# A change to a kernel

A Trainium2 kernel in Tile for eight cores. Each change is traced through the code before it is run; then its result is given, and at the end why.

## The inputs

From the reference program:

~~~python
D_MODEL = 2048
BATCH = 1
SEQ = 256
DEPTH = 2
N_A_LAYERS = DEPTH // 2
N_B_LAYERS = DEPTH - N_A_LAYERS
N_META = 16
D_FF = 4 * D_MODEL
GDN_HEAD_DIM = 128
GDN_QK_HEADS = D_MODEL // 128
GDN_V_HEADS = 2 * GDN_QK_HEADS
GDN_QK_DIM = GDN_QK_HEADS * GDN_HEAD_DIM
GDN_V_DIM = GDN_V_HEADS * GDN_HEAD_DIM
GDN_CONV_DIM = 2 * GDN_QK_DIM + GDN_V_DIM
GDN_IN_DIM = GDN_CONV_DIM + GDN_V_DIM + 2 * GDN_V_HEADS
GDN_CONV_K = 4
CHUNK = 64
DIFF_HEADS = D_MODEL // 256
DIFF_QK_DIM = 128
DIFF_V_DIM = 2 * DIFF_QK_DIM
DIFF_Q_DIM = DIFF_HEADS * 2 * DIFF_QK_DIM
DIFF_KV_DIM = DIFF_Q_DIM + DIFF_HEADS * DIFF_V_DIM
ROT_DIM = DIFF_QK_DIM // 4
ROPE_THETA = 500000.0
Q_BLOCK = 128
EPS = 1e-6
kernel_name = 'yoco_gdn_diffattn_hybrid'
_drawn_inputs = setup_float32
def setup_float32(seed: int = 0) -> dict:
    key = jax.random.key(0)
    ks = jax.random.split(key, 17)
    f32 = jnp.float32
    def dense(k, shape, fan_in):
        return jax.random.normal(k, shape, f32) * fan_in ** -0.5
    def gain(k, shape):
        return 1.0 + 0.05 * jax.random.normal(k, shape, f32)
    x = jax.random.normal(ks[0], (BATCH, SEQ, D_MODEL), f32)
    meta_tokens = jax.random.normal(ks[1], (N_META, D_MODEL), f32)
    norm_gains = gain(ks[2], (DEPTH, 4, D_MODEL))
    mlp_w_up = dense(ks[3], (DEPTH, D_MODEL, D_FF), D_MODEL)
    mlp_w_down = dense(ks[4], (DEPTH, D_FF, D_MODEL), D_FF)
    gdn_w_in = dense(ks[5], (N_A_LAYERS, D_MODEL, GDN_IN_DIM), D_MODEL)
    gdn_conv_w = dense(ks[6], (N_A_LAYERS, GDN_CONV_K, GDN_CONV_DIM), GDN_CONV_K)
    gdn_a_log = jnp.log(jax.random.uniform(ks[7], (N_A_LAYERS, GDN_V_HEADS), f32, 1.0, 16.0))
    dt = jnp.exp(jax.random.uniform(ks[8], (N_A_LAYERS, GDN_V_HEADS), f32,
                                    math.log(1e-3), math.log(1e-1)))
    gdn_dt_bias = dt + jnp.log(-jnp.expm1(-dt))
    gdn_o_norm = gain(ks[9], (N_A_LAYERS, GDN_HEAD_DIM))
    gdn_w_out = dense(ks[10], (N_A_LAYERS, GDN_V_DIM, D_MODEL), GDN_V_DIM)
    kv_norm = gain(ks[11], (D_MODEL,))
    w_kv = dense(ks[12], (D_MODEL, DIFF_KV_DIM), D_MODEL)
    diff_w_q = dense(ks[13], (N_B_LAYERS, D_MODEL, DIFF_Q_DIM), D_MODEL)
    diff_lambda = 0.1 * jax.random.normal(ks[14], (N_B_LAYERS, 4, DIFF_QK_DIM), f32)
    diff_subln = gain(ks[15], (N_B_LAYERS, DIFF_V_DIM))
    diff_w_o = dense(ks[16], (N_B_LAYERS, DIFF_HEADS * DIFF_V_DIM, D_MODEL), DIFF_HEADS * DIFF_V_DIM)
    return {'x': x, 'meta_tokens': meta_tokens, 'norm_gains': norm_gains,
            'mlp_w_up': mlp_w_up, 'mlp_w_down': mlp_w_down,
            'gdn_w_in': gdn_w_in, 'gdn_conv_w': gdn_conv_w, 'gdn_a_log': gdn_a_log,
            'gdn_dt_bias': gdn_dt_bias, 'gdn_o_norm': gdn_o_norm, 'gdn_w_out': gdn_w_out,
            'kv_norm': kv_norm, 'w_kv': w_kv, 'diff_w_q': diff_w_q, 'diff_lambda': diff_lambda,
            'diff_subln': diff_subln, 'diff_w_o': diff_w_o}
def setup_float32(seed=0):
    import zlib
    import numpy as np
    out = dict(_drawn_inputs(seed))
    spreads = {}
    factors = {'diff_lambda': 14.21}
    for name, (base, spread) in spreads.items():
        noise = np.random.default_rng([zlib.crc32(name.encode()), seed]).standard_normal(out[name].shape)
        drawn = base * np.exp(spread * noise) if base else spread * noise
        out[name] = __import__('jax').numpy.asarray(drawn.astype(out[name].dtype))
    for name, factor in factors.items():
        out[name] = (out[name] * factor).astype(out[name].dtype)
    return out
def setup_inputs():
    return {k: jnp.asarray(v).astype(jnp.bfloat16) for k, v in setup_float32(0).items()}
~~~

## The kernel

This version passes the check below. Parts that the changes do not touch are left out, as marked.

~~~python
import math
import ml_dtypes
import numpy as np
import concourse.bass as bass
from concourse import mybir
BF = mybir.dt.bfloat16
F32 = mybir.dt.float32
ALU = mybir.AluOpType
ACTF = mybir.ActivationFunctionType
AX = mybir.AxisListType
ALL8 = ("core_a", "core_b", "hbm")
GROUPS = [list(range(8))]
D = 2048
KT = 16
EPS = 1e-6
NEG = -1e30
LAMBDA_INIT = 0.8 - 0.6 * math.exp(-0.3)
NMETA = 16
LTOT = 272
RING = 37
def input_shard_spec():
    return {
        "mlp_w_up": (None, None, ALL8),
        "mlp_w_down": (None, ALL8, None),
        "gdn_w_out": (None, ALL8, None),
        "gdn_a_log": (None, ALL8),
        "gdn_dt_bias": (None, ALL8),
        "diff_w_q": (None, None, ALL8),
        "diff_w_o": (None, ALL8, None),
    }
def _slot_positions(s):
    if s == 0:
        return np.array([p for r in range(8) for p in [2 * r, 2 * r + 1] + [16 + 16 * r + j for j in range(16)]])
    return np.arange(144, 272)
# ... lines 35 to 63 left out
    names.append([k for k in t if k not in names[0] + names[1]])
# ... lines 65 to 73 left out
    rope = []
# ... lines 75 to 78 left out
    rope = np.concatenate(rope, 1).astype(np.float32)
    return big, off, rope
def kernel(tc, ins, outs):
    nc = tc.nc
    out = outs[0]
    V, A, G, T, SY = nc.vector, nc.scalar, nc.gpsimd, nc.tensor, nc.sync
    big, off, rope_np = _tables()
    big_d = [nc.inline_tensor(b, name="ctab%d" % i) for i, b in enumerate(big)]
    rope_d = nc.inline_tensor(rope_np, name="rtab")
    pid = nc.sync.partition_id()
    import contextlib
    es = contextlib.ExitStack()
    with es:
        P = es.enter_context(tc.sbuf_pool(name="per", bufs=1))
        W = es.enter_context(tc.sbuf_pool(name="wring", bufs=RING))
        S2 = es.enter_context(tc.sbuf_pool(name="scr", bufs=2))
        PM = es.enter_context(tc.psum_pool(name="pmm", bufs=3))
        PG = es.enter_context(tc.psum_pool(name="pg", bufs=5))
        PN = PG
        def st(shape, dt, name):
            return P.tile(shape, dt, name=name)
        SHARE = {
# ... lines 101 to 103 left out
            "xxt": "c3", "nsq": "c3",
            "gr": "c4",
            "osq": "c7", "sg0": "c7", "vT": "c7", "ar": "c7",
            "otg": "c8", "sg1": "c8", "asq": "c8",
            "orr": "c9", "l2sq": "c9", "l2r": "c9", "aw": "c9",
        }
        def sc(shape, dt, tag):
            if tag not in SHARE:
                return S2.tile(shape, dt, name=tag, tag=tag)
            w = 576 if dt == BF else 288
            t = S2.tile([128, w], dt, name=tag, tag=SHARE[tag])
            n = int(np.prod(shape[1:]))
            v = t[0 : shape[0], 0:n]
            return v if len(shape) == 2 else v.rearrange("p (a b) -> p a b", a=shape[1])
        def bank(pool, shape, dt=F32):
            tag = pool.name if hasattr(pool, "name") and isinstance(pool.name, str) else "b"
            t = pool.tile([128, 512] if dt == F32 else [128, 1024], dt, name="bank_%s" % ("f" if dt == F32 else "h"), tag="bank")
            return t
        def pview(pool, p, dims, dt=F32):
            t = bank(pool, None, dt)
            n = int(np.prod(dims))
            v = t[0:p, 0:n]
            if len(dims) == 2:
                return v.rearrange("p (a b) -> p a b", a=dims[0])
            if len(dims) == 3:
                return v.rearrange("p (a b c) -> p a b c", a=dims[0], b=dims[1])
            return v
        def bc(ap, axis, n):
            shape = list(ap.shape)
            shape.insert(axis, n)
            return ap.unsqueeze(axis).to_broadcast(shape)
        rr = [0]
        def evac(o, i):
            rr[0] += 1
            if rr[0] % 2:
                A.copy(o, i)
            else:
                V.tensor_copy(o, i)
# ... lines 142 to 145 left out
        def rsqrt(o, i, e=0, scale=1.0):
            p = o.shape[0]
            shape = list(o.shape)
            n = int(np.prod(shape[1:]))
            t = S2.tile([128, 512], F32, name="lnt", tag="lnt")[0:p, 0:n]
            if len(shape) == 3:
                t = t.rearrange("p (a b) -> p a b", a=shape[1])
            A.activation(t, i, ACTF.Ln, bias=epsc[0:p, e : e + 1], scale=scale)
            A.activation(o, t, ACTF.Exp, scale=-0.5)
        xin = ins["x"]
        meta = ins["meta_tokens"]
        CH = [(0, 16), (16, 128), (144, 128)]
        def wraw():
            return W.tile([128, 1024], BF, name="wu", tag="wu")
        ct = [st([128, b.shape[1]], BF, "ct%d" % i) for i, b in enumerate(big)]
        x_t = []
        for src in (xin[0, 0:128, :], meta[:, :], xin[0, 128:256, :]):
            n = src.shape[0]
            hs_ = [wraw(), wraw()]
            for i in range(2):
                SY.dma_start(out=hs_[i][0:n, :], in_=src[:, i * 1024 : i * 1024 + 1024])
            if not x_t:
                SY.dma_start(out=ct[0][:], in_=big_d[0][:, :])
            x_t.append(hs_)
        x_t = [x_t[1], x_t[0], x_t[2]]
        def C(name, p=128, n=None):
            i, o, w = off[name]
            return ct[i][0:p, o : o + (w if n is None else n)]
        rows1 = st([128, 128], BF, "rows1")
        rows2 = st([1, 128], BF, "rows2")
        rows3 = st([32, 128], BF, "rows3")
        cw = ins["gdn_conv_w"]
        G.dma_start(out=rows1[:], in_=ins["norm_gains"].rearrange("l g (k f) -> (l g k) f", f=128))
        G.dma_start(out=rows2[0:1, :], in_=ins["gdn_o_norm"][:, :])
        albc = st([128, 4], BF, "albc")
        dtbc = st([128, 4], BF, "dtbc")
        G.dma_start(out=albc[:], in_=ins["gdn_a_log"][0, :].partition_broadcast(128))
        G.dma_start(out=dtbc[:], in_=ins["gdn_dt_bias"][0, :].partition_broadcast(128))
        rope = st([32, 544], F32, "rope")
        lamt = st([128, 512], BF, "lamt")
        win = ins["gdn_w_in"]
        wba = st([128, KT, 8], BF, "wba")
        def wunit(src):
            t = W.tile([128, 1024], BF, name="wu", tag="wu")
            a = src.shape[1]
            SY.dma_start(out=t[:].rearrange("p (a b) -> p a b", a=a), in_=src)
            return t
        def wcols256(w2d, c0):
            units = []
            for u in range(4):
                src = w2d[u * 512 : (u + 1) * 512, c0].rearrange("(k p) c -> p k c", p=128)
                units.append(wunit(src))
            return lambda k, j: units[k // 4][:, (k % 4) * 256 + j * 128 : (k % 4) * 256 + j * 128 + 128]
        def transpose_rows(rows, n, name):
            ps = pview(PN, 128, [n], BF)
            T.transpose(ps, rows[0:n, :], C("ident", n, n))
            o = st([128, n], F32, name)
            V.tensor_copy(o[:], ps)
            return o
        qk_w = [wcols256(win[0], bass.ds(pid * 256 + 0, 256))]
        cvr = wraw()[0:4, :]
        r0 = 0
        for base, per in ((0, 256), (2048, 256), (4096, 512)):
            SY.dma_start(out=cvr[:, r0 : r0 + per], in_=cw[0, :, bass.ds(pid * per + base, per)])
            r0 += per
        SY.dma_start(out=ct[1][:], in_=big_d[1][:, :])
        for j, base in ((0, 12288), (4, 12320)):
            SY.dma_start(
                out=wba[:, :, j : j + 4],
                in_=win[0, :, bass.ds(pid * 4 + base, 4)].rearrange("(k p) c -> p k c", p=128),
            )
        qk_w.append(wcols256(win[0], bass.ds(pid * 256 + 2048, 256)))
        gt = transpose_rows(rows1, 128, "gt")
        g2 = transpose_rows(rows2, 1, "g2")
        def gain(l, g):
            o = (l * 4 + g) * 16
            return gt[:, o : o + 16]
        onh = g2[:, 0:1]
        def conv_tap(tile, tap):
            return cvh[:, tile, tap : tap + 1]
        dg = {}
        def make_diag(i):
            dg[i] = S2.tile([128, 2, 4, 128], BF, name="dg", tag=("mact0", "mact1", "recv0_0", "recv0_1")[i], bufs=1)
            for j in range(2):
                for tap in range(4):
                    V.tensor_scalar(dg[i][:, j, tap, :], C("ident"), conv_tap(2 * i + j, tap), None, ALU.mult)
        def silu(o, i, n):
            e = sc([128, 2, 144], F32, "sg0")[:, :, 0:n]
            A.activation(e, i, ACTF.Exp, scale=-1.0)
            V.tensor_scalar(e, e, 1e15, None, ALU.min)
            A.activation(e, e, ACTF.Ln, bias=1.0)
            sg = sc([128, 2, 144], BF, "sg1")[:, :, 0:n]
            A.activation(sg, e, ACTF.Exp, scale=-1.0)
            V.tensor_tensor(o, i, sg, ALU.mult)
        hnS = [
            S2.tile([128, KT, 144], BF, name="hnA", tag="hx0", bufs=1),
            S2.tile([128, KT, 128], BF, name="hnB", tag="hx1", bufs=1),
        ]
        for ci in (1, 0, 2):
            c0, n = CH[ci]
            hn0, h0 = (hnS[1], 0) if ci == 2 else (hnS[0], c0)
            xt = x_t[ci]
            ss = sc([128, 2], F32, "ss")
            xs = [wraw(), wraw()]
            A.activation(xs[0][0:n, :], xt[0][0:n, :], ACTF.Square, accum_out=ss[0:n, 0:1])
            V.scalar_tensor_tensor(xs[1][0:n, :], xt[1][0:n, :], 1.0, xt[1][0:n, :], ALU.mult, ALU.mult, accum_out=ss[0:n, 1:2])
            rs = sc([128, 1], F32, "rs")
            V.tensor_tensor(rs[0:n], ss[0:n, 0:1], ss[0:n, 1:2], ALU.add)
            rsqrt(rs[0:n], rs[0:n], scale=1.0 / D)
            for i in range(2):
                V.tensor_scalar(xs[i][0:n, :], xt[i][0:n, :], rs[0:n], None, ALU.mult)
            for q in range(4):
                ps = pview(PG, 128, [4, n], BF)
                for k in range(4):
                    kk = q * 4 + k
                    T.transpose(ps[:, k, :], xs[kk // 8][0:n, (kk % 8) * 128 : (kk % 8) * 128 + 128], C("ident", n, n))
                if q % 2 == 0 or n < 128:
                    V.tensor_tensor(hn0[:, q * 4 : q * 4 + 4, h0 : h0 + n], ps, bc(gain(0, 0)[:, q * 4 : q * 4 + 4], 2, n), ALU.mult)
                else:
                    for k in range(4):
# ... lines 266 to 268 left out
        for t in range(8):
            T.transpose(cvp[:, t, :], cvr[:, t * 128 : t * 128 + 128], C("ident", 4, 4))
        cvh = st([128, 8, 4], F32, "cvh")
        V.tensor_copy(cvh[:], cvp)
        ba = pview(PN, 128, [3, 8])
        for ci, c0 in enumerate((0, 16, 144)):
# ... lines 275 to 277 left out
        A.activation(th[:], ba[:, :, 0:4], ACTF.Exp, scale=-1.0)
        V.tensor_scalar(th[:], th[:], 1e30, 1.0, ALU.min, ALU.add)
        V.reciprocal(th[:], th[:])
        nbeta = st([128, 3, 4], F32, "nbeta")
        V.tensor_scalar(nbeta[:], th[:], -1.0, None, ALU.mult)
        aa = st([128, 3, 4], F32, "aa")
        V.tensor_tensor(aa[:], ba[:, :, 4:8], bc(dtbc[:], 1, 3), ALU.add)
        ab = st([128, 3, 4], F32, "ab")
        V.scalar_tensor_tensor(ab[:], aa[:], -1.0, aa[:], ALU.mult, ALU.min)
# ... lines 287 to 290 left out
        V.tensor_scalar(aa[:], aa[:], 0.0, None, ALU.max)
        V.tensor_tensor(aa[:], aa[:], ab[:], ALU.add)
        V.tensor_tensor(aa[:], aa[:], bc(ea[:], 1, 3), ALU.mult)
        ghl = st([128, 2, 3, 4], BF, "ghl")
        V.tensor_scalar(ghl[:, 0], aa[:], -1.0, None, ALU.mult)
        V.scalar_tensor_tensor(ghl[:, 1], aa[:], -1.0, ghl[:, 0], ALU.mult, ALU.subtract)
        STR = [(0, 144, 18, [0, 1]), (144, 128, 16, [2])]
        pc = st([128, 8, 3 + LTOT], BF, "pc")
# ... lines 299 to 301 left out
        gz = [st([128, 4, 144], BF, "gzA"), st([128, 4, 128], BF, "gzB")]
        def proj(s, w, ti):
            s0, n = STR[s][0], STR[s][1]
            ps = pview(PM, 128, [2, n])
            for j in range(2):
                for k in range(KT):
                    T.matmul(ps[:, j, :], w(k, j), hnS[s][:, k, :], start=(k == 0), stop=(k == KT - 1))
            return ps
        def conv(s, w, ti):
            s0, n = STR[s][0], STR[s][1]
            ps = proj(s, w, ti)
            A.copy(pc[:, ti : ti + 2, 3 + s0 : 3 + s0 + n], ps)
            cp = pview(PG, 128, [2, n])
            for j in range(2):
                for tap in range(4):
                    T.matmul(cp[:, j, :], dg[ti // 2][:, j, tap, :], pc[:, ti + j, s0 + tap : s0 + tap + n], start=(tap == 0), stop=(tap == 3))
            silu(sl[s][:, ti : ti + 2, :], cp, n)
        def l2(s, ti):
            n = STR[s][1]
            isq = ti == 0
            src = sl[s][:, ti : ti + 2, :]
            sq = sc([128, 2, 144], BF, "l2sq")
            A.activation(sq[:, :, 0:n], src, ACTF.Square)
            ps = pview(PG, 128, [2, n])
            T.matmul(ps, C("o128" if isq else "one"), sq[:, :, 0:n], start=True, stop=True)
            r = sc([128, 2, 144], BF, "l2r")
            rsqrt(r[:, :, 0:n], ps, 1 if isq else 0)
            V.tensor_tensor(kqn[s][:, :, 1 if isq else 0, :], src, r[:, :, 0:n], ALU.mult)
        pre = {0: {}, 1: {}, 2: {}}
        def cp(eng, dst, src):
            if eng:
                V.tensor_copy(dst, src)
            else:
                A.copy(dst, src)
        def two(p):
            return [pview(PG, p, [2, 128]) for _ in range(2)]
        def pre_decay(ci):
            c0, n = CH[ci]
            u = pre[ci]
            g_ = lambda hl, h: ghl[0:n, hl, ci, h : h + 1]
            gr = pview(PG, 128, [4, n])
            for h in range(4):
                for hl in range(2):
                    T.matmul(gr[:, h, :], g_(hl, h).to_broadcast([n, 128]), C("U", n, n), start=(h == 0 and hl == 0), stop=(h == 3 and hl == 1))
            eg = st([128, 4, n], BF, "eg%d" % ci)
            A.activation(eg[:], gr, ACTF.Exp)
            e = pview(PG, n, [4, n])
            T.matmul(e, C("ident", n, n), bc(C("mneg", n, n), 1, 4), start=True, stop=False)
            for hl in range(2):
                T.matmul(e, C("nU", n, n), bc(ghl[0:n, hl, ci, :], 2, n), start=False, stop=False)
            for h in range(4):
                for hl in range(2):
                    T.matmul(e[:, h, :], g_(hl, h).to_broadcast([n, n]), C("U", n, n), start=False, stop=(h == 3 and hl == 1))
            d = st([128, 4, n], BF, "dm%d" % ci)
            A.activation(d[0:n], e, ACTF.Exp)
            bm = st([128, 4, n], BF, "bm%d" % ci)
            for h in range(4):
                V.tensor_scalar(bm[0:n, h, :], C("Ustrict", n, n), nbeta[0:n, ci, h : h + 1], None, ALU.mult)
            dl = st([128, 4], F32, "dl%d" % ci)
            V.tensor_copy(dl[0:n], d[0:n, :, n - 1])
            u["d"], u["eg"], u["bm"], u["dl"] = d, eg, bm, dl
        def pre_inv(s, ci):
            c0, n = CH[ci]
            o = c0 - STR[s][0]
            u = pre[ci]
            d = u["d"]
            kk = pview(PG, n, [2, 2, n])
            for h in range(2):
                T.matmul(kk[:, h, 0], kqn[s][:, h, 0, o : o + n], kqn[s][:, h, 0, o : o + n], start=True, stop=True)
            km = sc([128, 4, 128], BF, "km")
            X = sc([128, 4, 128], BF, "xx")[0:n, :, 0:n]
            for h in range(2):
                hh = slice(2 * h, 2 * h + 2)
                V.tensor_tensor(km[0:n, hh, 0:n], bc(kk[:, h, 0], 1, 2), d[0:n, hh, :], ALU.mult)
            V.tensor_tensor(X, km[0:n, :, 0:n], u["bm"][0:n], ALU.mult)
            xtp = pview(PG, n, [4, n], BF)
            for h in range(4):
                T.transpose(xtp[:, h, :], X[:, h, :], C("ident", n, n))
            XT = sc([128, 4, 128], BF, "xxt")[0:n, :, 0:n]
            cp(ci % 2, XT, xtp)
            yield
            levels = []
            b = 2
            while b < n:
                levels.append(b)
                b *= 2
            if ci == 0:
                pmt = S2.tile([128, 3, 4, n], BF, name="pm0", tag="pm0", bufs=1)
                pm = [pmt[0:n, i] for i in range(3)]
            else:
                tags = [("send0", 2), ("send1", 2), ("recv1_%d" % (ci - 1), 1)]
                pts = [S2.tile([128, 2, 4, 128], BF, name="pm", tag=t_, bufs=b_) for t_, b_ in tags]
                pm = [pts[i // 2][0:n, i % 2] for i in range(6)]
            t1 = sc([128, 4, n], BF, "tw%d" % ci)[0:n]
            t1t = sc([128, 4, n], BF, "twt%d" % ci)[0:n]
            V.tensor_tensor(t1, X, bc(C("lv1", n, n), 1, 4), ALU.mult)
            V.tensor_tensor(t1, t1, bc(C("ident", n, n), 1, 4), ALU.add)
            def mk(i):
                if i < len(levels):
                    V.tensor_tensor(pm[i], XT, bc(C("lvT%d" % levels[i], n, n), 1, 4), ALU.mult)
            mk(0)
            V.tensor_tensor(t1t, XT, bc(C("lv1T", n, n), 1, 4), ALU.mult)
            V.tensor_tensor(t1t, t1t, bc(C("ident", n, n), 1, 4), ALU.add)
            Wt, WtT = t1, t1t
            mk(1)
            yield
            for i, b in enumerate(levels):
                last = b * 2 >= n
                up = pview(PG, n, [4, n])
                for h in range(4):
                    T.matmul(up[:, h, :], pm[i][:, h, :], Wt[:, h, :], start=True, stop=True)
                um = sc([128, 4, n], BF, "um%d" % ci)[0:n]
                cp(ci % 2, um, up)
                tp = pview(PG, n, [4, n])
                T.matmul(tp, C("ident", n, n), Wt, start=True, stop=False)
                for h in range(4):
                    T.matmul(tp[:, h, :], WtT[:, h, :], um[:, h, :], start=False, stop=(h == 3))
                if last:
                    nw = st([128, 4, n], BF, "wt%d" % ci)[0:n]
                else:
                    nw = sc([128, 4, n], BF, "tw%d" % ci)[0:n]
                cp(ci % 2, nw, tp)
                if not last:
                    tpt = pview(PG, n, [4, n])
                    T.matmul(tpt, C("ident", n, n), WtT, start=True, stop=False)
                    for h in range(4):
                        T.matmul(tpt[:, h, :], um[:, h, :], WtT[:, h, :], start=False, stop=(h == 3))
                    nwt = sc([128, 4, n], BF, "twt%d" % ci)[0:n]
                    cp(1 - ci % 2, nwt, tpt)
                    WtT = nwt
                Wt = nw
                mk(i + 2)
                yield
            u["W"] = Wt
        def pre_rest(s, ci):
            c0, n = CH[ci]
            o = c0 - STR[s][0]
            u = pre[ci]
            d, eg = u["d"], u["eg"]
            ke = st([128, 4, n], BF, "ke%d" % ci)
            qe = st([128, 4, n], BF, "qe%d" % ci)
            for h in range(2):
                hh = slice(2 * h, 2 * h + 2)
                if ci:
                    V.tensor_tensor(ke[:, hh, :], bc(kqn[s][:, h, 0, o : o + n], 1, 2), eg[:, hh, :], ALU.mult)
                    V.tensor_tensor(qe[:, hh, :], bc(kqn[s][:, h, 1, o : o + n], 1, 2), eg[:, hh, :], ALU.mult)
            if ci < 2:
                ktp = pview(PG, n, [2, 128], BF)
                for h in range(2):
                    T.transpose(ktp[:, h, :], kqn[s][:, h, 0, o : o + n], C("ident"))
                kts = st([128, 4, 128], BF, "kts%d" % ci)
                for h in range(4):
                    if h % 2:
                        A.activation(kts[0:n, h, :], ktp[:, h // 2, :], ACTF.Copy, scale=u["dl"][0:n, h : h + 1])
                    else:
                        V.tensor_scalar(kts[0:n, h, :], ktp[:, h // 2, :], u["dl"][0:n, h : h + 1], None, ALU.mult)
                u["kts"] = kts
            aq = st([128, 4, n], BF, "aq%d" % ci)
            qk = pview(PG, n, [2, n])
            for h in range(2):
                T.matmul(qk[:, h], kqn[s][:, h, 0, o : o + n], kqn[s][:, h, 1, o : o + n], start=True, stop=True)
                V.tensor_tensor(aq[0:n, 2 * h : 2 * h + 2, :], bc(qk[:, h], 1, 2), d[0:n, 2 * h : 2 * h + 2, :], ALU.mult)
            u["qe"], u["ke"], u["aq"] = qe, ke, aq
        def zproj(s, w, hi):
            n = STR[s][1]
            ps = proj(s, w, None)
            silu(gz[s][:, hi : hi + 2, :], ps, n)
        oT = [st([128, 4, 8, 18], BF, "oTA"), st([128, 4, 8, 16], BF, "oTB")]
        state = [None, None]
        def run_core(s, ci):
            c0, n = CH[ci]
            o = c0 - STR[s][0]
            u = pre[ci]
            S, Ss = state
            u["S"] = S
            rp = two(n)
            r = sc([128, 4, 128], BF, "gr")
            for i in range(2):
                for j in range(2):
                    h = 2 * i + j
                    T.matmul(rp[i][:, j, :], sl[s][:, 4 + h, o : o + n], C("nident"), start=True, stop=(S is None))
                    if S is not None:
                        T.matmul(rp[i][:, j, :], u["ke"][:, h, :], S[:, h, :], start=False, stop=True)
                cp(i, r[0:n, 2 * i : 2 * i + 2], rp[i])
            vp = two(n)
            vn = st([128, 4, 128], BF, "vn%d" % ci)
            for i in range(2):
                for j in range(2):
                    h = 2 * i + j
                    T.matmul(vp[i][:, j, :], u["W"][:, h, :], r[0:n, h, :], start=True, stop=True)
                if i:
                    V.tensor_tensor(vn[0:n, 2:4], vp[1], bc(nbeta[0:n, ci, 2:4], 2, 128), ALU.mult)
                else:
                    for h in (0, 1):
                        A.activation(vn[0:n, h, :], vp[0][:, h, :], ACTF.Copy, scale=nbeta[0:n, ci, h : h + 1])
            u["vn"] = vn
            if ci < 2:
                sp = two(128)
                Sn = st([128, 4, 128], BF, "S%d" % ci)
                for i in range(2):
                    if S is not None:
                        T.matmul(sp[i], C("ident"), Ss[:, 2 * i : 2 * i + 2, :], start=True, stop=False)
                    for j in range(2):
                        h = 2 * i + j
                        T.matmul(sp[i][:, j, :], u["kts"][0:n, h, :], vn[0:n, h, :], start=(S is None), stop=(S is None or j == 1))
                    cp(i, Sn[:, 2 * i : 2 * i + 2], sp[i])
                if ci == 0:
                    Ss = st([128, 4, 128], BF, "Ss")
                    for h in range(4):
                        V.tensor_scalar(Ss[:, h, :], Sn[:, h, :], pre[1]["eg"][:, h, 127:128], None, ALU.mult)
                state[0], state[1] = Sn, Ss
        def run_out(s, ci):
            c0, n = CH[ci]
            o = c0 - STR[s][0]
            u = pre[ci]
            S, vn = u["S"], u["vn"]
            op = pview(PG, 128, [4, n])
            for h in range(4):
                if S is not None:
                    T.matmul(op[:, h, :], S[:, h, :], u["qe"][:, h, :], start=True, stop=False)
                T.matmul(op[:, h, :], vn[0:n, h, :], u["aq"][0:n, h, :], start=(S is None), stop=True)
            sq = sc([128, 4, 128], BF, "osq")
            A.activation(sq[:, :, 0:n], op, ACTF.Square)
            tg = sc([128, 4, 128], BF, "otg")
            V.scalar_tensor_tensor(tg[:, :, 0:n], op, onh, gz[s][:, :, o : o + n], ALU.mult, ALU.mult)
            np_ = pview(PG, 128, [4, n])
            T.matmul(np_, C("od128"), sq[:, :, 0:n], start=True, stop=True)
            rr_ = sc([128, 4, 128], BF, "orr")
            rsqrt(rr_[:, :, 0:n], np_)
            if ci == 0:
                dst = oT[s][:, :, :, 0:2]
                w = 2
            elif ci == 1:
                dst = oT[s][:, :, :, 2:18]
                w = 16
            else:
                dst = oT[s][:, :, :, :]
                w = 16
            V.tensor_tensor(
                dst,
                tg[:, :, 0:n].rearrange("p h (r t) -> p h r t", t=w),
                rr_[:, :, 0:n].rearrange("p h (r t) -> p h r t", t=w),
                ALU.mult,
            )
        for ci in range(3):
            pre_decay(ci)
        for s in (0, 1):
            for blk, ti in ((0, 0), (1, 2)):
                if s == 0:
                    make_diag(blk)
                conv(s, qk_w[blk], ti)
                l2(s, ti)
        for _ in pre_inv(0, 0):
            pass
        live = [pre_inv(0, 1), pre_inv(1, 2)]
        while live:
            live = [g for g in live if next(g, 1) != 1]
        pre_rest(0, 0)
        pre_rest(0, 1)
        pre_rest(1, 2)
        v_w = [wcols256(win[0], bass.ds(pid * 512 + 4096 + 256 * b, 256)) for b in range(2)]
        for s in (0, 1):
            for b in range(2):
                if s == 0:
                    make_diag(2 + b)
                conv(s, v_w[b], 4 + 2 * b)
            for ci in STR[s][3]:
                run_core(s, ci)
        SY.dma_start(out=ct[2][:], in_=big_d[2][:, :])
        z_w = [wcols256(win[0], bass.ds(pid * 512 + 8192 + 256 * b, 256)) for b in range(2)]
        for s in (0, 1):
            for b in range(2):
                zproj(s, z_w[b], 2 * b)
            for ci in STR[s][3]:
                run_out(s, ci)
        SY.dma_start(out=rope[:], in_=rope_d[:, :])
        SY.dma_start(out=rows3[0:16, :], in_=ins["kv_norm"].rearrange("(k f) -> k f", f=128))
        SY.dma_start(out=rows3[16:18, :], in_=ins["diff_subln"].rearrange("o (k f) -> (o k) f", f=128))
        SY.dma_start(out=lamt[:], in_=ins["diff_lambda"].rearrange("o a b -> (o a b)").partition_broadcast(128))
        h_own = [st([128, KT, 18], F32, "hA"), st([128, KT, 16], F32, "hB")]
        for s in (0, 1):
            nt = STR[s][2]
            for q in range(2):
                xo = wraw()
                cols = slice(q * 1024, q * 1024 + 1024)
                if s == 0:
                    SY.dma_start(out=xo[0:2, :], in_=meta[bass.ds(pid * 2, 2), cols])
                    SY.dma_start(out=xo[2:18, :], in_=xin[0, bass.ds(pid * 16, 16), cols])
                else:
                    SY.dma_start(out=xo[0:16, :], in_=xin[0, bass.ds(pid * 16 + 128, 16), cols])
                ps = pview(PN, 128, [8, nt], BF)
                for k in range(8):
                    T.transpose(ps[:, k, :], xo[0:nt, k * 128 : (k + 1) * 128], C("ident", nt, nt))
                V.tensor_copy(h_own[s][:, q * 8 : q * 8 + 8, :], ps)
        def row_parallel(s, nt, w, nk, rhs, send):
            n = 8 * nt
            per = 512 // n
            for half in range(2):
                o = 0
                while o < 8:
                    m = min(per, 8 - o)
                    ps = pview(PM, 128, [m, n])
                    for j in range(m):
                        for k in range(nk):
                            T.matmul(ps[:, j, :], w(k, half * 8 + o + j), rhs(k), start=(k == 0), stop=(k == nk - 1))
                    dst = send[half][:, :, o : o + m, :].rearrange("p r o t -> p o r t")
                    evac(dst, ps.rearrange("p o (r t) -> p o r t", t=nt))
                    o += m
                yield half
        def bcast_r(r, nt):
            return bc(r, 1, KT)
        def rms(x_sb, nt):
            sq = sc([128, KT, 18], BF, "nsq")
            A.activation(sq[:, :, 0:nt], x_sb, ACTF.Square)
            ps = pview(PN, 128, [nt])
            for k in range(KT):
                T.matmul(ps, C("od2048"), sq[:, k, 0:nt], start=(k == 0), stop=(k == KT - 1))
            r = sc([128, 18], F32, "nr")
            rsqrt(r[:, 0:nt], ps)
            return r[:, 0:nt]
        cnt = [0]
        def sublayer(s, nt, produce, gpost, gpre, hsl, final=False):
            cnt[0] += 1
            tagn = "%d" % cnt[0]
            send = [S2.tile([128, 8, 8, 18], BF, name="send", tag="send%d" % i) for i in range(2)]
            send = [t[:, :, :, 0:nt] if nt == 18 else t[:].rearrange("p r o t -> p (r o t)")[:, 0 : 64 * nt].rearrange("p (r o t) -> p r o t", r=8, o=8) for t in send]
            recv = [S2.tile([128, 8, 8 * nt], BF, name="recv", tag="recv%d_%d" % (s, i), bufs=1) for i in range(2)]
            if final:
                hx = S2.tile([128, 2, 1024], BF, name="hxf", tag="hx%d" % s, bufs=1)
                hs = [S2.tile([128, 128], BF, name="hsf", tag="hsf%d" % q) for q in range(2)]
            else:
                hx = S2.tile([128, 8, KT * nt], BF, name="hx", tag="hx%d" % s, bufs=1)
                hs = S2.tile([128, KT * nt], BF, name="hs", tag="hs%d" % s)
            with tc.collective(replica_groups=GROUPS, shared_outs=[recv[0][:], recv[1][:], hx[:]], sems=4 if final else 3, stream="s%d" % s) as cc:
                m = pview(PN, 128, [KT, nt])
                for half in produce(send):
                    inc = cc.remote_dma_broadcast_einops(
                        recv[half][:], send[half].rearrange("p r o t -> p r (o t)"), remote_sem=cc.sems[half], rearrange="R p S f -> S p R f"
                    )
                    cc.wait_inc(cc.sems[half], inc, acquire=[recv[half][:]])
                for half in range(2):
                    for r in range(8):
                        T.matmul(
                            m[:, half * 8 : half * 8 + 8, :], C("ident"), recv[half][:, r, :],
                            start=(r == 0), stop=(r == 7),
                        )
                r1 = rms(m, nt)
                mg = sc([128, KT, 18], F32, "mg")[:, :, 0:nt]
                V.tensor_tensor(mg, m, bc(gpost, 2, nt), ALU.mult)
                V.tensor_tensor(mg, mg, bcast_r(r1, nt), ALU.mult)
                h = hsl
                V.tensor_tensor(h, h, mg, ALU.add)
                if not final:
                    r2 = rms(h, nt)
                    hv = hs[:].rearrange("p (k t) -> p k t", k=KT)
                    if gpre is not None:
                        hg = sc([128, KT, 18], F32, "hg")[:, :, 0:nt]
                        V.tensor_tensor(hg, h, bc(gpre, 2, nt), ALU.mult)
                    else:
                        hg = h
                    V.tensor_tensor(hv, hg, bcast_r(r2, nt), ALU.mult)
                else:
                    tp = pview(PN, 128, [2, 128], BF)
                    hb = sc([128, KT, 16], BF, "hb")
                    V.tensor_copy(hb[:], h)
                    for q in range(2):
                        T.transpose(tp[:, q, :], hb[:, q * 8 : q * 8 + 8, :], C("ident"))
                    A.copy(hs[0][:], tp[:, 0])
                    V.tensor_copy(hs[1][:], tp[:, 1])
                if final:
                    for q in range(2):
                        inc = cc.remote_dma_broadcast_einops(hx[:, q, :], hs[q][:].rearrange_multi_partition("(k t) f -> k t f", k=8), remote_sem=cc.sems[2 + q], repeat="R k t f -> S (R t) (k f)")
                        cc.wait_inc(cc.sems[2 + q], inc, acquire=[hx[:, q, :]])
                else:
                    inc = cc.remote_dma_broadcast_einops(hx[:], hs[:], remote_sem=cc.sems[2], repeat="R p f -> S p R f")
                    cc.wait_inc(cc.sems[2], inc, acquire=[hx[:]])
            return hx
        def wrows(w2d, nk):
            units = {}
            for half in range(2):
                for k in range(nk):
                    units[half, k] = wunit(w2d[k * 128 : (k + 1) * 128, half * 1024 : half * 1024 + 1024].unsqueeze(1))
            return lambda k, o: units[o // 8, k][:, (o % 8) * 128 : (o % 8) * 128 + 128]
        def wup(w2d):
            units = [wunit(w2d[k * 128 : (k + 1) * 128, :].unsqueeze(1)) for k in range(KT)]
            return lambda k, o: units[k][:, o * 128 : o * 128 + 128]
        def hxk(hx, nt, k):
            return hx[:].rearrange("p r (k t) -> p r k t", k=KT)[:, :, k, :]
        wo_w = wrows(ins["gdn_w_out"][0], 4)
        hx = [None, None]
        for s in (0, 1):
            nt = STR[s][2]
            def prod(send, s=s, nt=nt):
                yield from row_parallel(s, nt, wo_w, 4, lambda k: oT[s][:, k], send)
            hx[s] = sublayer(s, nt, prod, gain(0, 1), gain(0, 2), h_own[s][:])
        def mlp(l, nts, gpost, gpre, hsl, final=False):
            uw = wup(ins["mlp_w_up"][l])
            dw = wrows(ins["mlp_w_down"][l], 8)
            res = []
            acts = []
            for s in (0, 1):
                nt = nts[s]
                n = 8 * nt
                act = S2.tile([128, 8, n], BF, name="mact", tag="mact%d" % s, bufs=1)
                per = 512 // n
                o = 0
                while o < 8:
                    m = min(per, 8 - o)
                    ps = pview(PM, 128, [m, n])
                    for j in range(m):
                        for k in range(KT):
                            T.matmul(ps[:, j, :], uw(k, o + j), hxk(hx[s], nt, k), start=(k == 0), stop=(k == KT - 1))
                    rl = sc([128, 576], BF, "rl")
                    rv_ = rl[:, 0 : m * n].rearrange("p (a b) -> p a b", a=m)
                    A.activation(rv_, ps, ACTF.Relu)
                    V.tensor_tensor(act[:, o : o + m, :], rv_, rv_, ALU.mult)
                    o += m
                acts.append(act)
            for s in (0, 1):
                def prod(send, s=s):
                    yield from row_parallel(s, nts[s], dw, 8, lambda k: acts[s][:, k, :], send)
                res.append(sublayer(s, nts[s], prod, gpost, gpre, hsl[s], final))
            return res
        hx = mlp(0, (18, 16), gain(0, 3), None, [h_own[0][:], h_own[1][:]])
        lamp = st([128, 2, 128], F32, "lamp")
        lv = lamt[:].rearrange("p (a b c) -> p a b c", a=2, b=2)
        V.tensor_tensor(lamp[:], lv[:, :, 0, :], lv[:, :, 1, :], ALU.mult)
        lams = st([128, 2], F32, "lams")
        V.tensor_reduce(lams[:], lamp[:], AX.X, ALU.add)
        A.activation(lams[:], lams[:], ACTF.Exp)
        nlam = st([128, 1], F32, "nlam")
        V.tensor_tensor(nlam[:], lams[:, 1:2], lams[:, 0:1], ALU.subtract)
        V.tensor_scalar(nlam[:], nlam[:], -LAMBDA_INIT, None, ALU.add)
        g3 = transpose_rows(rows3, 18, "g3")
        kvn = g3[:, 0:16]
        subg = st([128, 2], F32, "subg")
        V.tensor_scalar(subg[:], g3[:, 16:18], 1.0 - LAMBDA_INIT, None, ALU.mult)
        def fold(blocks, gains):
            return blocks
        def wcols_folded(w2d, c0, gn):
            units = []
            for u in range(4):
                src = w2d[u * 512 : (u + 1) * 512, c0].rearrange("(k p) c -> p k c", p=128)
                t = wunit(src)
                tv = t[:].rearrange("p (k c) -> p k c", k=4)
                for k in range(4):
                    V.tensor_scalar(tv[:, k], tv[:, k], gn[:, u * 4 + k : u * 4 + k + 1], None, ALU.mult)
                units.append(t)
            return lambda k, j: units[k // 4][:, (k % 4) * 256 + j * 128 : (k % 4) * 256 + j * 128 + 128]
        wkv = ins["w_kv"]
        k_w = wcols_folded(wkv, bass.ds(pid * 256, 256), kvn)
        q_w = wcols_folded(ins["diff_w_q"][0], slice(0, 256), gain(1, 0))
        v_w2 = wcols_folded(wkv, bass.ds(pid * 256 + 2048, 256), kvn)
        wo2 = wrows(ins["diff_w_o"][0], 2)
        kTs = [st([128, 2, 144], BF, "kTA"), st([128, 2, 128], BF, "kTB")]
        vts = []
        RO = [(0, 144), (288, 416)]
        h1 = [h_own[0][:, :, 2:18], h_own[1][:]]
        def roped(s, nt, w, q_only, dst):
# ... lines 761 to 765 left out
            for j in range(2):
                for k in range(KT):
                    T.matmul(ps[:, j, :], w(k, j), hv[:, :, k, t0:full], start=(k == 0), stop=(k == KT - 1))
            A.copy(dst, ps)
            pp = pview(PG, 32, [2, n])
            T.matmul(pp, C("perm"), dst, start=True, stop=True)
            c0, s0 = RO[s]
            cs = rope[:, c0 : c0 + 8 * full].rearrange("p (r t) -> p r t", t=full)[:, :, t0:full]
            sn = rope[:, s0 : s0 + 8 * full].rearrange("p (r t) -> p r t", t=full)[:, :, t0:full]
            t2 = sc([32, 2, 144], F32, "rt2")
            t1_ = sc([32, 2, 144], F32, "rt1")
            for j in range(2):
                V.tensor_tensor(t2[:, j, 0:n].rearrange("p (r t) -> p r t", t=nt), pp[:, j].rearrange("p (r t) -> p r t", t=nt), sn, ALU.mult)
                V.tensor_tensor(t1_[:, j, 0:n].rearrange("p (r t) -> p r t", t=nt), ps[0:32, j].rearrange("p (r t) -> p r t", t=nt), cs, ALU.mult)
            V.tensor_tensor(dst[0:32], t1_[:, :, 0:n], t2[:, :, 0:n], ALU.add)
        for s in (0, 1):
            ntk = STR[s][2]
            n = 8 * ntk
            roped(s, ntk, k_w, False, kTs[s][:])
            qT = S2.tile([128, 2, 128], BF, name="qT", tag="qT")
            roped(s, 16, q_w, True, qT[:])
            ps = pview(PM, 128, [2, n])
            for j in range(2):
                for k in range(KT):
                    T.matmul(ps[:, j, :], v_w2(k, j), hxk(hx[s], ntk, k), start=(k == 0), stop=(k == KT - 1))
            vT = sc([128, 2, 144], BF, "vT")
            A.copy(vT[:, :, 0:n], ps)
            tiles = [(0, 128), (128, 16)] if s == 0 else [(0, 128)]
            for o, m in tiles:
                vp = pview(PG, m, [256], BF)
                for j in range(2):
                    T.transpose(vp[:, j * 128 : (j + 1) * 128], vT[:, j, o : o + m], C("ident"))
                vt = st([128, 256], BF, "vt%d_%d" % (s, o))
                V.tensor_copy(vt[0:m, :], vp)
                vts.append((s, o, m, vt))
            nk = 144 if s == 0 else 272
            ex = sc([128, 2, 272], F32, "ex")
            mx = sc([128, 2], F32, "mx")
            sm = sc([128, 2], F32, "sm")
            for mp in range(2):
                sp = pview(PG, 128, [nk])
                if s == 0:
                    T.matmul(sp, C("ident"), C("mA"), start=True, stop=False)
# ... lines 809 to 841 left out
            oa = S2.tile([128, 2, 128], BF, name="oa", tag="oa")
            for j in range(2):
                V.scalar_tensor_tensor(oa[:, j, :], op[:, j, :], subg[:, j : j + 1], ar[:], ALU.mult, ALU.mult)
            def prod(send, oa=oa, s=s):
                yield from row_parallel(s, 16, wo2, 2, lambda k: oa[:, k, :], send)
# ... lines 847 to 851 left out
~~~

## The check

Each version is built for the chip and then run in the instruction-level simulator with its race detector on. The run must end, and the outputs must be finite and agree with the reference within bounds. A version can fail by a data race, a semaphore race, a deadlock, NaN or inf, wrong values, a read of memory that it has not written, or a refusal by the build. The simulator fills memory that was never written with NaN and refuses most reads of bytes that still belong to an earlier tile. Tile gives a tile its slot at its first write; tiles of one tag take their slots in the order in which the code first writes them, while other ready work may be reordered; a deadlock over slots is found when the kernel is built. The race detector takes semaphore waits and drains, with what follows from them, as order. Queue order serves between TensorE's matmuls and transposes, except in the row-tile case below; on another engine it does not order a compute instruction's write after an earlier compute instruction's read, whatever the distance. It also counts as data races, when nothing orders them, two engines on one PSUM bank and 32-partition quadrant, reads included; two matmuls from different row tiles of one tiling mode into one bank and quadrant; and two Pool instructions in which different Q7 cores both read or both write the same 16 partitions, the cores being counted from each operand's start partition. A wait on an engine's compute instruction covers its earlier compute instructions. Most reads of SBUF or PSUM bytes last written under another tensor's name are refused, padding included.

## Change 1, to the kernel above

~~~diff
--- before.py
+++ after.py
@@ -202,7 +202,7 @@
             o = st([128, n], F32, name)
             V.tensor_copy(o[:], ps)
             return o
-        qk_w = [wcols256(win[0], bass.ds(pid * 256 + 0, 256))]
+        qk_w = [None, wcols256(win[0], bass.ds(pid * 256 + 2048, 256))]
         cvr = wraw()[0:4, :]
         r0 = 0
         for base, per in ((0, 256), (2048, 256), (4096, 512)):
@@ -214,7 +214,7 @@
                 out=wba[:, :, j : j + 4],
                 in_=win[0, :, bass.ds(pid * 4 + base, 4)].rearrange("(k p) c -> p k c", p=128),
             )
-        qk_w.append(wcols256(win[0], bass.ds(pid * 256 + 2048, 256)))
+        qk_w[0] = wcols256(win[0], bass.ds(pid * 256 + 0, 256))
         gt = transpose_rows(rows1, 128, "gt")
         g2 = transpose_rows(rows2, 1, "g2")
         def gain(l, g):
@@ -345,13 +345,10 @@
                     T.matmul(gr[:, h, :], g_(hl, h).to_broadcast([n, 128]), C("U", n, n), start=(h == 0 and hl == 0), stop=(h == 3 and hl == 1))
             eg = st([128, 4, n], BF, "eg%d" % ci)
             A.activation(eg[:], gr, ACTF.Exp)
-            e = pview(PG, n, [4, n])
-            T.matmul(e, C("ident", n, n), bc(C("mneg", n, n), 1, 4), start=True, stop=False)
+            e = gr[0:n]
+            T.matmul(e, C("ident", n, n), bc(C("mneg", n, n), 1, 4), start=False, stop=False)
             for hl in range(2):
-                T.matmul(e, C("nU", n, n), bc(ghl[0:n, hl, ci, :], 2, n), start=False, stop=False)
-            for h in range(4):
-                for hl in range(2):
-                    T.matmul(e[:, h, :], g_(hl, h).to_broadcast([n, n]), C("U", n, n), start=False, stop=(h == 3 and hl == 1))
+                T.matmul(e, C("nU", n, n), bc(ghl[0:n, hl, ci, :], 2, n), start=False, stop=(hl == 1))
             d = st([128, 4, n], BF, "dm%d" % ci)
             A.activation(d[0:n], e, ACTF.Exp)
             bm = st([128, 4, n], BF, "bm%d" % ci)
@@ -378,7 +375,7 @@
             for h in range(4):
                 T.transpose(xtp[:, h, :], X[:, h, :], C("ident", n, n))
             XT = sc([128, 4, 128], BF, "xxt")[0:n, :, 0:n]
-            cp(ci % 2, XT, xtp)
+            cp(ci == 2, XT, xtp)
             yield
             levels = []
             b = 2
@@ -411,7 +408,7 @@
                 for h in range(4):
                     T.matmul(up[:, h, :], pm[i][:, h, :], Wt[:, h, :], start=True, stop=True)
                 um = sc([128, 4, n], BF, "um%d" % ci)[0:n]
-                cp(ci % 2, um, up)
+                cp(ci == 2, um, up)
                 tp = pview(PG, n, [4, n])
                 T.matmul(tp, C("ident", n, n), Wt, start=True, stop=False)
                 for h in range(4):
@@ -420,14 +417,13 @@
                     nw = st([128, 4, n], BF, "wt%d" % ci)[0:n]
                 else:
                     nw = sc([128, 4, n], BF, "tw%d" % ci)[0:n]
-                cp(ci % 2, nw, tp)
+                A.copy(nw, tp)
                 if not last:
                     tpt = pview(PG, n, [4, n])
-                    T.matmul(tpt, C("ident", n, n), WtT, start=True, stop=False)
                     for h in range(4):
-                        T.matmul(tpt[:, h, :], um[:, h, :], WtT[:, h, :], start=False, stop=(h == 3))
+                        T.matmul(tpt[:, h, :], um[:, h, :], WtT[:, h, :], start=True, stop=True)
                     nwt = sc([128, 4, n], BF, "twt%d" % ci)[0:n]
-                    cp(1 - ci % 2, nwt, tpt)
+                    V.tensor_tensor(nwt, tpt, WtT, ALU.add)
                     WtT = nwt
                 Wt = nw
                 mk(i + 2)
@@ -545,10 +541,9 @@
             )
         for ci in range(3):
             pre_decay(ci)
-        for s in (0, 1):
-            for blk, ti in ((0, 0), (1, 2)):
-                if s == 0:
-                    make_diag(blk)
+        for blk, ti in ((1, 2), (0, 0)):
+            make_diag(blk)
+            for s in (0, 1):
                 conv(s, qk_w[blk], ti)
                 l2(s, ti)
         for _ in pre_inv(0, 0):
@@ -560,24 +555,10 @@
         pre_rest(0, 1)
         pre_rest(1, 2)
         v_w = [wcols256(win[0], bass.ds(pid * 512 + 4096 + 256 * b, 256)) for b in range(2)]
-        for s in (0, 1):
-            for b in range(2):
-                if s == 0:
-                    make_diag(2 + b)
-                conv(s, v_w[b], 4 + 2 * b)
-            for ci in STR[s][3]:
-                run_core(s, ci)
         SY.dma_start(out=ct[2][:], in_=big_d[2][:, :])
+        for b in range(2):
+            make_diag(2 + b)
         z_w = [wcols256(win[0], bass.ds(pid * 512 + 8192 + 256 * b, 256)) for b in range(2)]
-        for s in (0, 1):
-            for b in range(2):
-                zproj(s, z_w[b], 2 * b)
-            for ci in STR[s][3]:
-                run_out(s, ci)
-        SY.dma_start(out=rope[:], in_=rope_d[:, :])
-        SY.dma_start(out=rows3[0:16, :], in_=ins["kv_norm"].rearrange("(k f) -> k f", f=128))
-        SY.dma_start(out=rows3[16:18, :], in_=ins["diff_subln"].rearrange("o (k f) -> (o k) f", f=128))
-        SY.dma_start(out=lamt[:], in_=ins["diff_lambda"].rearrange("o a b -> (o a b)").partition_broadcast(128))
         h_own = [st([128, KT, 18], F32, "hA"), st([128, KT, 16], F32, "hB")]
         for s in (0, 1):
             nt = STR[s][2]
@@ -691,9 +672,21 @@
         hx = [None, None]
         for s in (0, 1):
             nt = STR[s][2]
+            for b in range(2):
+                conv(s, v_w[b], 4 + 2 * b)
+            for ci in STR[s][3]:
+                run_core(s, ci)
+            for b in range(2):
+                zproj(s, z_w[b], 2 * b)
+            for ci in STR[s][3]:
+                run_out(s, ci)
             def prod(send, s=s, nt=nt):
                 yield from row_parallel(s, nt, wo_w, 4, lambda k: oT[s][:, k], send)
             hx[s] = sublayer(s, nt, prod, gain(0, 1), gain(0, 2), h_own[s][:])
+        SY.dma_start(out=rope[:], in_=rope_d[:, :])
+        SY.dma_start(out=rows3[0:16, :], in_=ins["kv_norm"].rearrange("(k f) -> k f", f=128))
+        SY.dma_start(out=rows3[16:18, :], in_=ins["diff_subln"].rearrange("o (k f) -> (o k) f", f=128))
+        SY.dma_start(out=lamt[:], in_=ins["diff_lambda"].rearrange("o a b -> (o a b)").partition_broadcast(128))
         def mlp(l, nts, gpost, gpre, hsl, final=False):
             uw = wup(ins["mlp_w_up"][l])
             dw = wrows(ins["mlp_w_down"][l], 8)
~~~

### Trace

1. The diff in order.
 - `qk_w`: column base 2048 is loaded first and base 0 later, filling `qk_w[1]` and `qk_w[0]`. Touches the `wu` ring order.
 - `pre_decay`: `e` becomes `gr[0:n]`, the same PSUM bank; the separate bank and its eight U matmuls go.
 - `pre_inv`: the copy engine is chosen by `ci == 2`; `nw` is always copied by ScalarE; `tpt` loses its identity matmul and VectorE adds `WtT`.
 - Q/K loop: `blk` is now outer, in order (1,2), (0,0), with `s` inner.
 - The V conv, `run_core`, zproj and `run_out` loops move down into the `gdn_w_out` loop, per `s`. `make_diag(2)` and `make_diag(3)` stay early. Tags `recv0_0` and `recv0_1`, plus the PG and PM bank order, are touched.
 - The rope, `rows3` and `lamt` loads move below that loop.

2. `qk_w`. The list is `[None, units]`, and index 0 is assigned before any use. `conv(s, qk_w[blk], ti)` with blk 1, ti 2 takes base 2048, and blk 0, ti 0 takes base 0, which is the former pairing. Nothing is read from the `None`.

3. `pre_decay`, ci=0, n=16. `gr` is [128,4,16]. Its first matmul has `start=(h == 0 and hl == 0)`; seven more follow without start. By the Trainium skill's PSUM page, the start clears the whole bank's bits on the quadrants written, and each later write either overwrites and sets a clear bit or adds on a set one. So after eight matmuls every column of the 4×16 holds its sum with the bit set. `A.activation(eg[:], gr, ACTF.Exp)` reads it and leaves the bits alone. By that page's bits alone, `mneg` and two nU matmuls with `start=False` then add onto rows 0:16.

4. Is the sum the same? The old `e` added `g_(hl,h).to_broadcast([n, n])` times U; rows 0:n of `gr`, built with `[n, 128]`, are the same numbers. The exp of `eg` precedes the first add because both touch one tile, and Tile orders a write after an earlier read. For ci=1 and 2, n=128, 4×128 fp32 is exactly 2 KiB, one bank. The values agree.

5. `pre_inv`, ci=1, first level b=2. `tpt[:, h, :]` gets one matmul per head with start and stop. Head 1's start clears head 0's bits, not its data, and head 0 receives no further matmul. `V.tensor_tensor(nwt, tpt, WtT, ALU.add)` has one PSUM input and one SBUF bf16 input, which is legal on VectorE, and it writes SBUF.

6. Does `nwt` land on `WtT`'s bytes? Tag `twt1` has two slots: `t1t` takes 0, the first `nwt` takes 1, the next takes 0 after `t1t`'s readers finish, the add among them. At a middle level the two operands are again opposite slots. At b=64 for n=128 (b=8 for n=16) `last` is true and no `nwt` is made. The slot alternation closes this.

7. Q/K loop. `make_diag(1)` uses tag `mact1`, then `make_diag(0)` uses `mact0`; they are separate tags. `conv(1, ..., 2)` reads `pc` columns from 144 on, whose first three are the tail of s=0's copy for the same `ti`, written one call earlier. The zero columns at the left and the making of `sl`, `kqn` lie in left-out lines 299 to 301, unchanged. `l2` still selects by `ti == 0`. `pre_inv` follows both.

8. Moved diag tiles. `make_diag(2)` writes a tile under tag `recv0_0`, and `make_diag(3)` one under `recv0_1`, each with `bufs=1`. Their readers are the conv matmuls `dg[ti // 2][:, j, tap, :]` with ti 4 and 6, for s=0 and s=1. Now the s=1 reads are in the second trip of the `gdn_w_out` loop.

9. Between the two trips stands `sublayer(0, ...)`. It makes `recv` with `tag="recv%d_%d" % (s, i), bufs=1`, so `recv0_0` and `recv0_1`. Question: can these receive their only slots before conv(1) has read the diag tiles? The release of `dg[2]` depends on all its accessors, including the s=1 conv matmuls. So the broadcast into `recv[0]` must come after conv(1, v_w[0], 4), and that into `recv[1]` after conv(1, v_w[1], 6).

10. Can conv(1) run ahead of sublayer(0)'s collective? Its SBUF data do not come from it: `hnS[1]` is in `hx1`, `v_w` is loaded, and the silu scratch is ordinary. Its projection takes a PM bank. The preceding PM banks are those of `row_parallel(0, ...)`, which need only `oT[0]`, `wo_w` and `send`, and `evac` frees them. So `proj` can go.

11. The next bank in conv is `cp = pview(PG, 128, [2, n])`. PG has five slots and one tag, since `bank` always passes `tag="bank"`. `PN = PG`, so in sublayer(0) `m = pview(PN, 128, [KT, nt])` takes the same tag, as do the banks of the two `rms` calls. In the code's order of first writes: banks of `run_out(0, 1)`, then `m`, then the rms banks, then conv(1)'s `cp`.

12. Tiles of one tag are first written in code order. The first write of `m` is `T.matmul(m[:, half * 8 : ...], C("ident"), recv[half][:, r, :], start=(r == 0), ...)` with half=0, r=0. It needs `recv[0]` to have arrived under `cc.wait_inc(cc.sems[half], ...)`. Following the chain: `cp` of conv(1) comes after `m`; `m` waits for `recv[0]`; `recv[0]` waits for the slot of `dg[2]`; `dg[2]` waits for the taps that write `cp`. The chain closes on itself.

13. Does five slots help? A free slot does not change the order of first writes, so `cp` cannot overtake `m` while `m` has no data. Does a stray conv(1) bank come from PM? Only `proj` uses PM; the taps that read `dg` write the PG bank. So the cycle has no escape. Before the diff both streams' V convs preceded the sublayers, so the diag tiles were dead by the time `recv0_*` was written.

14. Remaining places. The weight ring: v, z, four `xo` and eight `wo_w` units total 8+8+4+8=28 of 37, so conv(1)'s weights are resident without needing an MLP unit to move. `send` tags are two-deep and their earlier `pm` tiles are finished. `hx0` is written after zproj(0) read `hnS[0]`. The rope, `rows3` and `lamt` readers (`lamp`, `g3`, `roped`) come after the MLP, later than the moved loads.

15. Weighing. The arithmetic edits of steps 5 and 6 hold, and the moved loads are still ahead of their readers. The fault is the lifetime of `dg[2]` and `dg[3]` stretched across the tile that must reuse their one slot, with the PG order tying conv(1) behind `m`. It does not depend on a lucky schedule, and a slot deadlock is found when the kernel is built. The forecast is a deadlock, met before any output value is produced.

Verdict before the run: it deadlocks (chance of passing: 5 in 100).

### Result

The version deadlocked.

~~~text
concourse.bass_interp.DeadlockException: Deadlock detected!
Tile recv_1555 (needed by I-1560, InstRemoteDMABroadcastHostgenTriggerAnt from kernel.py::616) is waiting for a slot of tag 'recv0_0' of pool 'scr' (bufs=1); all of that tag's slots are held by dg_1168.
Tile recv_1556 (needed by I-1560, InstRemoteDMABroadcastHostgenTriggerAnt from kernel.py::616) is waiting for a slot of tag 'recv0_1' of pool 'scr' (bufs=1); all of that tag's slots are held by dg_1177.
Tile wu_2156 (needed by I-2157, InstDMACopy from kernel.py::191) is waiting for a slot of tag 'wu' (without tag= or offset=, a tile's tag is its name) of pool 'wring' (bufs=37); all of that tag's slots are held by wu_1254, wu_1256, wu_1258, wu_1260, wu_1262, wu_1264, wu_1266, wu_1268, wu_2098, wu_2100, wu_2102, wu_2104, wu_2106, wu_2108, wu_2110, wu_2112, wu_2114, wu_2116, wu_2118, wu_2120, wu_2122, wu_2124, wu_2126, wu_2128, wu_2130, wu_2132, wu_2134, wu_2136, wu_2138, wu_2140, wu_2142, wu_2144, wu_2146, wu_2148, wu_2150, wu_2152, wu_2154.
If the tiles on a line above must be live at the same time, raise bufs= for their tag or give some of them another tag.
Core 0, ins I-1601, InstRemoteDMABroadcastHostgenTriggerAnt from kernel.py::619 deadlocked waiting for instruction I-1560, InstRemoteDMABroadcastHostgenTriggerAnt from kernel.py::616 to complete in instruction I-1601
Core 0, ins I-1602, InstRemoteWaitInc from kernel.py::622 deadlocked waiting for instruction I-1601, InstRemoteDMABroadcastHostgenTriggerAnt from kernel.py::619 to complete in instruction I-1602
Core 0, ins I-1602, InstRemoteWaitInc from kernel.py::622 deadlocked waiting for instruction I-1560, InstRemoteDMABroadcastHostgenTriggerAnt from kernel.py::616 to start in instruction I-1602
Core 0, ins I-1641, InstRemoteDMABroadcastHostgenTriggerAnt from kernel.py::619 deadlocked waiting for instruction I-1560, InstRemoteDMABroadcastHostgenTriggerAnt from kernel.py::616 to complete in instruction I-1641
[cut]
~~~

## Why change 1 failed

Another version passed the same check. Against the failing version:

~~~diff
--- before.py
+++ after.py
@@ -225,7 +225,7 @@
             return cvh[:, tile, tap : tap + 1]
         dg = {}
         def make_diag(i):
-            dg[i] = S2.tile([128, 2, 4, 128], BF, name="dg", tag=("mact0", "mact1", "recv0_0", "recv0_1")[i], bufs=1)
+            dg[i] = S2.tile([128, 2, 4, 128], BF, name="dg", tag=("recv0_0", "recv0_1", "mact0", "mact1")[i], bufs=1)
             for j in range(2):
                 for tap in range(4):
                     V.tensor_scalar(dg[i][:, j, tap, :], C("ident"), conv_tap(2 * i + j, tap), None, ALU.mult)
@@ -345,10 +345,13 @@
                     T.matmul(gr[:, h, :], g_(hl, h).to_broadcast([n, 128]), C("U", n, n), start=(h == 0 and hl == 0), stop=(h == 3 and hl == 1))
             eg = st([128, 4, n], BF, "eg%d" % ci)
             A.activation(eg[:], gr, ACTF.Exp)
-            e = gr[0:n]
-            T.matmul(e, C("ident", n, n), bc(C("mneg", n, n), 1, 4), start=False, stop=False)
+            e = pview(PG, n, [4, n])
+            T.matmul(e, C("ident", n, n), bc(C("mneg", n, n), 1, 4), start=True, stop=False)
             for hl in range(2):
-                T.matmul(e, C("nU", n, n), bc(ghl[0:n, hl, ci, :], 2, n), start=False, stop=(hl == 1))
+                T.matmul(e, C("nU", n, n), bc(ghl[0:n, hl, ci, :], 2, n), start=False, stop=False)
+            for h in range(4):
+                for hl in range(2):
+                    T.matmul(e[:, h, :], g_(hl, h).to_broadcast([n, n]), C("U", n, n), start=False, stop=(h == 3 and hl == 1))
             d = st([128, 4, n], BF, "dm%d" % ci)
             A.activation(d[0:n], e, ACTF.Exp)
             bm = st([128, 4, n], BF, "bm%d" % ci)
~~~

The message says `recv_1555` waits for tag `recv0_0`, held by `dg_1168`, and `recv_1556` for `recv0_1`, held by `dg_1177`. These are the tiles that `make_diag(2 + b)` writes, one slot each (`bufs=1`). Their last readers are the taps `dg[ti // 2][:, j, tap, :]` of `conv(1, v_w[b], 4 + 2 * b)`. The change moved these into the second trip of the `gdn_w_out` loop, behind `sublayer(0, ...)`.

That sublayer's broadcasts fill `recv0_0` and `recv0_1`, so they wait for those taps. The taps write `cp`, a bank of `PG`. `m` comes from the same pool and tag (`PN = PG`, `tag="bank"`) and is first written earlier in the code, by a matmul that reads `recv[0]`. The rule deciding it is Tile's, as the check states it: tiles of one tag are first written in code order. So `cp` waits for `m`, `m` for `recv`, `recv` for `dg`, and `dg` for `cp`. The message names only the `recv`/`dg` link; the PG link is likely, read from the code.

The `wu_2156` line is likely a consequence: eight held units, likely `wo_w`, plus 29 later ones fill all 37 slots.

Hunk 1 of the repair cures it. `dg[0]` and `dg[1]`, whose readers end in the Q/K loop, take the `recv0` tags. `dg[2]` and `dg[3]` take the `mact` tags, next written in `mlp`. Before the change, both V convs preceded the sublayers, which freed the slots.

On a chip. The build stops while the instructions are being ordered, so no program exists and nothing reaches a chip.

The trace in hindsight. The forecast was right. Steps 9 to 12 decided it: the slot of `dg[2]` that `recv[0]` must wait for, then "`cp` of conv(1) comes after `m`". The result confirms the slot wait for both tags and settles step 15's early stop. Step 14's ring total holds: 8+8+4+8 is 28 of 37. The trace did not foresee the `wu` ring line, but that likely follows from the same stall. Step 7 rests partly on left-out lines 299 to 301 and says so. The reuse of `gr` in steps 3 and 4 was not run to an output, and the passing version went back to the separate bank, so the result leaves it open.

To carry over. When readers of a one-slot tile move past a stage that reuses its tag, check whether that stage must first finish something the readers wait for, including bank order in a shared PSUM pool tag.
